# Two-layer mixer of attention, retention and convolution with squared-ReLU MLP

A Trainium2 kernel in Tile, and a series of changes to it. Each change is traced through the code, then its result is given.

Each layer normalizes the tokens, mixes them by attention, retention and gated convolution, and then runs a squared-ReLU feed-forward with residuals. Every large matmul goes through `mm3`, which sums three float32r products of high and low parts in PSUM. `FeedUp` computes the up-projection by a Strassen-Winograd scheme: `early` does part of it during the mixer's epilogue, and `rest` loops over eight column groups `q`, with the sums `t1` to `t4` and the quarter `b22` split once, just before the loop or at `q == 0`, into `rows[3]` to `rows[7]` and the results stored to `fd`. `feed_down` takes the blocks that `rest` returns in `order` and runs the same scheme for the down-projection. Blocks come from pools with one slot per name, and the framework orders engines and DMAs by the overlapping reads and writes it traces.

## The inputs

The reference program's inputs, by name, type and shape:

~~~text
x: float32 [1, 1024, 1024]
norm_mix_pre: float32 [2, 1024]
norm_mix_post: float32 [2, 1024]
norm_mlp_pre: float32 [2, 1024]
norm_mlp_post: float32 [2, 1024]
w_in: float32 [2, 1024, 3200]
attn_rel_bias: float32 [2, 6, 257]
conv_w: float32 [2, 31, 256]
conv_b: float32 [2, 256]
conv_ln_g: float32 [2, 256]
conv_ln_b: float32 [2, 256]
w_out: float32 [2, 1024, 1024]
w_up: float32 [2, 1024, 4096]
w_down: float32 [2, 4096, 1024]
~~~

## The kernel

This version passes the check below. Parts that the changes do not touch are left out, as marked.

~~~python
from contextlib import ExitStack
import numpy as np
import concourse.bass as bass
import concourse.tile as tile
from concourse import mybir
from concourse._compat import with_exitstack
F32 = mybir.dt.float32
F32R = mybir.dt.float32r
AF = mybir.ActivationFunctionType
ALU = mybir.AluOpType
PSUM = bass.MemoryType.PSUM
DRAM = bass.MemoryType.DRAM
P = 128
S = 1024
D = 1024
NT = S // P
KT = D // P
DEPTH = 2
FF = 4096
HEADS = 6
CK = 31
BIG = 1e30
EPS = 1e-6
LAG = 100
LEFTS = [0, 4, 1, 5, 2, 6, 3, 7]
OFF = 2
GAMMA = [1.0 - 2.0 ** (-5 - h) for h in range(HEADS)]
# ... lines 28 to 49 left out
):
    nc = tc.nc
    const = ctx.enter_context(tc.tile_pool(name="const", bufs=1))
    dram = ctx.enter_context(tc.tile_pool(name="dram", bufs=1, space=DRAM))
    small = ctx.enter_context(tc.tile_pool(name="small", bufs=4))
    bpool = ctx.enter_context(tc.tile_pool(name="bpool", bufs=1))
    places = {"d": [0, 1], "s": [2, 3], "r": [4, 5], "o": [6], "t": [7]}
    pools, banks = {}, {}
    def open_psum(order, n):
# ... lines 59 to 62 left out
        for i in order:
            pools[i] = tc.alloc_tile_pool(name=f"psum{i}", bufs=1, space=PSUM, reuse_waits="tile",
                                          side="left" if i < 2 else "right")
            got.append([pools[i].tile([P, 1024 // n], F32, name=f"pb{n}_{i}_{j}") for j in range(n)])
        return got
    STACKS = ([0, 1], [3, 2])
    def as_banks():
        for order in STACKS:
            for i, pair in zip(order, open_psum(order, 2)):
                banks[2 * i], banks[2 * i + 1] = pair
    def as_pairs(which):
        return [pair[0] for pair in open_psum(STACKS[which], 1)]
    as_banks()
    ctx.callback(lambda: [pools[i].release() for i in (1, 0, 2, 3)])
    def bank(tag):
        i = places[tag][0]
        places[tag].append(places[tag].pop(0))
        return banks[i]
    ring = ["d", "s", "r"]
    def dense_bank():
        ring.append(ring.pop(0))
        return bank(ring[-1])
    class Block:
        def __init__(self, pool, name, stays):
            self.pool, self.name, self.stays = pool, name, stays
        def tile(self, dt=F32):
            return self.pool.tile([P, 2048], dt, name=self.name)
    kept = [Block(bpool, f"kb{i}", True) for i in range(13)]
    kblock = Block(bpool, "kk", True)
    class Double:
        def __init__(self, name):
            self.name = name
        def tile(self):
            return bpool.tile([P, 4096], F32, name=self.name)
        def two(self):
            t = self.tile()
            return t[:, 0:2048], t[:, 2048:4096]
    doubles = Double("ma"), Double("mb")
    def quad(b):
        return b.rearrange("p (a n) -> p a n", a=4)
    def halves(b):
        return [b[:, 1024 * i:1024 * i + 1024] for i in range(2)]
    def load_const(src, shape, name):
        t = const.tile(shape, F32, name=name)
        nc.sync.dma_start(out=t, in_=src)
        return t
    nhalf = const.tile([P, 2], F32, name="nhalf")
    nc.gpsimd.memset(nhalf, -0.5)
    class Weights:
        def __init__(self, blocks):
            self.raw, self.n = quad(blocks[0].tile()), 0
            self.hi, self.lo = [[quad(b.tile(F32R)) for b in blocks[i:i + 2]] for i in (1, 3)]
# ... lines 115 to 125 left out
    def rstd_of(ss, n, width, scale, eps):
        ms = small.tile([P, n], F32, name=f"ms{n}")
        nc.gpsimd.tensor_scalar(
            out=ms, in0=ss, scalar1=scale / width, scalar2=scale * eps, op0=ALU.mult, op1=ALU.add
        )
        r = small.tile([P, n], F32, name=f"rstd{n}")
        nc.gpsimd.tensor_tensor(out=r, in0=ms, in1=nhalf[:, :n], op=ALU.pow)
        return r
    def mm3(ps, a_hi, a_lo, b_hi, b_lo, first, last, more=False):
        nc.tensor.matmul(ps, lhsT=a_hi, rhs=b_hi, start=first, stop=False, skip_group_check=more)
        nc.tensor.matmul(ps, lhsT=a_hi, rhs=b_lo, start=False, stop=False, skip_group_check=more)
        nc.tensor.matmul(ps, lhsT=a_lo, rhs=b_hi, start=False, stop=last, skip_group_check=more)
    class HT:
        def __init__(self, blocks):
            self.h = [[quad(blocks[2 * i + j].tile(F32R)) for j in range(2)] for i in range(2)]
            self.l = [[quad(blocks[4 + 2 * i + j].tile(F32R)) for j in range(2)] for i in range(2)]
        def hi(self, half, k):
            return self.h[half][k // 4][:, k % 4, :]
        def lo(self, half, k):
            return self.l[half][k // 4][:, k % 4, :]
        def put(self, half, j, cs, ps):
            hi, lo = self.h[half][j][:, :, cs], self.l[half][j][:, :, cs]
            nc.scalar.copy(hi, ps)
            nc.vector.tensor_tensor(out=lo, in0=ps, in1=hi.bitcast(F32), op=ALU.subtract)
    class Quarters:
        def __init__(self, blocks):
            self.raw = {(j, n): blocks[2 * j + n].tile() for j in range(2) for n in range(2)}
            self.parts = {j: [quad(blocks[4 + 2 * j + i].tile(F32R)) for i in range(2)] for j in range(2)}
            self.t2 = None
        def put(self, half, j, cs, ps):
            raw = quad(self.raw[j, half])[:, :, cs]
            nc.scalar.copy(raw, ps)
            if half == 0:
# ... lines 159 to 161 left out
            else:
                t1 = quad(self.raw[0, 0])[:, :, cs]
                out, sub = (t1, t1) if j == 0 else (quad(self.t2)[:, :, cs], t1)
                nc.vector.tensor_tensor(out=out, in0=raw, in1=sub, op=ALU.subtract)
    def square_sum(ss, t, junk):
        nc.scalar.activation(out=junk, in_=t, func=AF.Square, accum_out=ss)
    def load_x(t, x_src, epool, parts=1, xt=None):
        if xt is None:
            xt = epool.tile([P, D], F32, name="xt")
        n = D // parts
        for c in range(parts):
            nc.sync.dma_start(out=xt[:, c * n:(c + 1) * n], in_=x_src[t * P:(t + 1) * P, c * n:(c + 1) * n])
        return xt
    def prenorm(t, xt, h, gpre, ht, lag, parts=1):
        n = D // parts
        ss = small.tile([P, parts], F32, name=f"ss{parts}")
        for c in range(parts):
            square_sum(ss[:, c:c + 1], xt[:, c * n:(c + 1) * n], h[:, c * n:(c + 1) * n])
        if parts > 1:
            r = rstd_sum(ss)
        else:
            r = rstd_of(ss, 1, float(D), 1.0, EPS)
        for c in range(parts):
            cs = slice(c * n, (c + 1) * n)
            nc.vector.scalar_tensor_tensor(out=h[:, cs], in0=xt[:, cs], scalar=r, in1=gpre[:, cs],
                                           op0=ALU.mult, op1=ALU.mult)
        if lag is None:
            return
        turn_tile(t, h, ht, lag)
    def turn_tile(t, h, ht, lag=0):
        half, tl = divmod(t, 4)
        for j in range(2):
            with tc.high_priority(offset=-lag):
                ps = bank("ot"[j]).rearrange("p (a b) -> p a b", b=P)
                for i in range(4):
                    k = 4 * j + i
                    nc.tensor.transpose(out=ps[:, i, :], in_=h[:, k * P:(k + 1) * P], identity=ident)
            ht.put(half, j, slice(tl * P, (tl + 1) * P), ps)
    def rstd_sum(ss):
        ms = small.tile([P, 1], F32, name="ms2h")
        nc.vector.tensor_scalar(out=ms, in0=ss[:, 0:1], scalar1=ss[:, 1:2], scalar2=1.0 / D,
                                op0=ALU.add, op1=ALU.mult)
        nc.vector.tensor_scalar_add(ms, ms, EPS)
        r = small.tile([P, 1], F32, name="rstd2h")
        nc.gpsimd.tensor_tensor(out=r, in0=ms, in1=nhalf[:, 0:1], op=ALU.pow)
        return r
    def residual(t, xt, zs, ss, gpost, x_dst, pool=None):
        for c in range(2):
            cs = slice(c * 512, (c + 1) * 512)
            eng = nc.gpsimd if c == 0 and pool is None else nc.vector
            zg = zs[c] if pool is None else pool[:, cs]
            eng.tensor_tensor(out=zg, in0=zs[c], in1=gpost[:, cs], op=ALU.mult)
            zs[c] = zg
        r = rstd_sum(ss)
        for c in range(2):
            cs = slice(c * 512, (c + 1) * 512)
            nc.vector.scalar_tensor_tensor(out=xt[:, cs], in0=zs[c], scalar=r, in1=xt[:, cs],
                                           op0=ALU.mult, op1=ALU.add)
            nc.sync.dma_start(out=x_dst[t * P:(t + 1) * P, cs], in_=xt[:, cs])
    def load_gain(pool, src, l, name, g=None):
        if g is None:
            g = pool.tile([P, D], F32, name=name, bufs=1)
        nc.sync.dma_start(out=g, in_=src[l:l + 1, :].broadcast_to([P, D]))
        return g
    class Groups(dict):
        def pop(self, key):
            got = dict.pop(self, key)
            return got if isinstance(got[0], tuple) and len(got[0]) == 2 and not isinstance(got[0][1], int) else load_group(got)
    groups = Groups()
    def load_group(srcs):
        return [weights.load(s, n) for s, n in srcs]
    def prep(key, srcs):
        if key not in groups:
            groups[key] = srcs
    def prep_now(key):
        groups[key] = load_group(groups[key])
    IN_GROUPS = [(0, 384), (384, 512), (896, 512), (1408, 256), (1664, 512), (2176, 512), (2688, 512)]
    IN_ORDER = [0, 1, 2, 3, 0, 4, 5, 6]
    def prep_in(l, g):
        c0, n = IN_GROUPS[IN_ORDER[g]]
        prep(("in", l, g), [(w_in[l, k * P:(k + 1) * P, c0:c0 + n], n) for k in range(KT)])
    KORD = [3, 4, 5, 6, 7, 0, 1, 2]
    def prep_out(l, c):
        prep(("out", l, c), [(w_out[l, k * P:(k + 1) * P, c * 512:(c + 1) * 512], 512) for k in KORD])
    def sub(eng, out, a, b):
        eng.tensor_tensor(out=out, in0=a, in1=b, op=ALU.subtract)
    def add(eng, out, a, b):
        eng.tensor_tensor(out=out, in0=a, in1=b, op=ALU.add)
    def parts_of(raw, hi, lo):
        nc.scalar.copy(hi, raw)
        nc.vector.tensor_tensor(out=lo, in0=raw, in1=hi.bitcast(F32), op=ALU.subtract)
        return hi, lo
    class FeedUp:
        def __init__(self, l, quarters, wb, fd):
            self.l, self.quarters, self.wb, self.fd = l, quarters, wb, fd
            self.wring = None
        def split(self, raw, block):
            hi, lo = [quad(h) for h in halves(block.tile(F32R))]
            return parts_of(raw, hi, lo)
        def fetch(self, raw, j, q):
            r = quad(raw)
            nc.sync.dma_start(out=r, in_=w_up[self.l, j * 512:(j + 1) * 512, q * 512:(q + 1) * 512]
                              .rearrange("(a p) c -> p a c", p=P))
            return r
        def weights_a(self):
            self.mixa = doubles[0].two()
            self.quarters.t2 = self.mixa[0]
            self.r = [self.fetch(self.mixa[1], 0, 0)]
            self.w1 = self.split(self.r[0][:, :, 0:256], self.wb[0])
        def weights_b(self):
            self.kraw = kblock.tile()
            self.r.append(self.fetch(self.kraw, 1, 0))
        def early(self, pairs):
            wb, self.z, self.y = self.wb, *pairs
            self.u = [halves(x) for x in doubles[1].two()]
            first, second = self.quarters.parts[0], self.quarters.parts[1]
            tmp = quad(wb[1].tile())
            for j in range(2):
                nc.sync.dma_start(out=tmp[:, :, 256 * j:256 * j + 256],
                                  in_=w_up[self.l, j * 512:(j + 1) * 512, 512:768].rearrange("(a p) c -> p a c", p=P))
            self.product(self.z, self.w1, first)
            nc.scalar.copy(self.u[0][0], self.z)
            v1 = self.split(tmp[:, :, 0:256], wb[2])
            yield
            self.product(self.y, v1, first)
            nc.scalar.copy(self.u[1][0], self.y)
            w2 = self.split(self.r[1][:, :, 0:256], wb[4])
            v2 = self.split(tmp[:, :, 256:512], wb[3])
            yield
            for i, (ps, w) in enumerate(((self.z, w2), (self.y, v2))):
                self.product(ps, w, second, True)
                self.square(self.u[i][1], ps)
        def product(self, ps, w, rhs, more=False):
            for k in range(4):
                for f in range(2):
                    fs = slice(f * P, (f + 1) * P)
                    mm3(ps[:, 512 * f:512 * f + 512], w[0][:, k, fs], w[1][:, k, fs], rhs[0][:, k, :], rhs[1][:, k, :],
                        k == 0 and not more, k == 3, more)
        def square(self, x, src=None):
            nc.scalar.activation(out=x, in_=x if src is None else src, func=AF.Relu)
            nc.scalar.activation(out=x, in_=x, func=AF.Square)
        def rest(self, hb, fb, pairs):
            R, V, G, wb = self.quarters.raw, nc.vector, nc.gpsimd, self.wb
            x, d = pairs[1], pairs[0]
            a, b, c = self.y, x, self.z
            rows = {1: self.quarters.parts[0], 2: self.quarters.parts[1]}
            product, square = self.product, self.square
            t1, t2, t3, t4, b22 = R[0, 0], self.quarters.t2, R[0, 1], R[1, 0], R[1, 1]
            def moving_part(i, raw, hi, lo):
                rows[i] = parts_of(quad(raw), quad(hi.tile(F32R)), quad(lo.tile(F32R)))
            def moving(i):
                if i == 7:
                    sub(V, t3, b22, t3)
                moving_part(i, *{6: (t2, fb[0], fb[1]), 7: (t3, fb[2], fb[3]), 5: (t1, fb[4], fb[6]),
                                 4: (t4, hb[1], hb[3]), 3: (b22, hb[0], wb[1])}[i])
            ring = [wb[2], wb[0], wb[3]]
            s1, s2 = [quad(h) for h in halves(fb[5].tile())]
            raws = [wb[4], self.mixa[1], kblock]
            def turn(ring):
                ring.append(ring.pop(0))
                return ring[-1]
            def load(q):
                out = []
                for j in range(2):
                    t = turn(raws)
                    out.append(self.fetch(t.tile() if isinstance(t, Block) else t, j, q))
                return out
            def quarters_of(r):
                return [r[j][:, :, 256 * f:256 * f + 256] for j in range(2) for f in range(2)]
            def weights_of(i, r):
                a11, a21, a12, a22 = quarters_of(r)
                return self.split({1: a11, 2: a12, 3: a12, 4: a22, 5: s1, 6: s2, 7: a21}[i], turn(ring))
            def stationary_sums(r):
                a11, a21, a12, a22 = quarters_of(r)
                add(G, s1, a21, a22)
                sub(G, s2, s1, a11)
                sub(G, a21, a11, a21)
            def last_sum(r):
                a11, a21, a12, a22 = quarters_of(r)
                sub(G, a12, a12, s2)
            def keep(kind, q, x):
                nc.sync.dma_start(out=self.fd[kind, q], in_=x)
            r = self.r
            stationary_sums(r)
            moving(5)
            u3, q21 = halves(self.mixa[0])
            for q in range(8):
                u2, q11 = self.u[q % 2]
                if q > 1:
                    product(a, weights_of(1, r), rows[1])
                    nc.scalar.copy(u2, a)
                if q == 0:
                    w = weights_of(5, r)
                    moving(6)
                    product(d, w, rows[5])
                w = weights_of(6, r)
                if q == 0:
                    moving(7)
                product(b, w, rows[6])
                add(V, u2, b, u2)
                if q > 1:
                    product(a, weights_of(2, r), rows[2], True)
                    square(q11, a)
                last_sum(r)
                keep(0, q, q11)
                if q == 0:
                    sub(V, t4, t4, t2)
                else:
                    product(d, weights_of(5, r), rows[5])
                add(V, u3, d, u2)
                w = weights_of(7, r)
                if q == 0:
                    moving(3)
                product(c, w, rows[7])
                add(V, u3, c, u3)
                square(u3)
                keep(3, q, u3)
                w = weights_of(3, r)
                if q == 0:
                    moving(4)
                    own = halves(hb[2].tile())
                product(d, w, rows[3], True)
                q12, f1 = own
                add(V, q12, d, u2)
                square(q12)
                w = weights_of(4, r)
                product(c, w, rows[4], True)
                if q < 7:
                    r = load(q + 1)
                    stationary_sums(r)
                add(V, q21, c, u2)
                square(q21)
                keep(1, q, q21)
                add(G, f1, q12, u3)
                keep(4, q, f1)
                sub(G, u2, f1, q11)
                keep(5, q, u2)
                sub(G, q12, q11, q12)
                keep(6, q, q12)
                sub(G, q11, q21, u2)
                keep(2, q, q11)
            order = [raws[0], *hb[4:6], fb[0], fb[1], *hb[6:8], fb[4], fb[5], fb[6], raws[1], fb[2], fb[3], ring[0],
                     hb[0], wb[1], ring[1], hb[1], hb[3], ring[2], raws[2], hb[2]]
            return [b for b in order if isinstance(b, Block)]
    def feed_down(l, free, fd, x_src, x_dst, last, pairs):
        V = nc.vector
        free = list(free)
        def take(dt=F32):
            b = free.pop(0)
            return b, b.tile(dt)
        def give(*blocks):
            free.extend(blocks)
        KIND = {1: 0, 2: 1, 3: 2, 4: 3, 5: 4, 6: 5, 7: 6}
        SEQ = [1, 6, 2, 5, 7, 3, 4]
        def load_f(i, g):
            b, raw = take()
            nc.sync.dma_start(out=raw.rearrange("p (g n) -> p g n", g=2),
                              in_=fd[KIND[i], 2 * g:2 * g + 2].rearrange("g p n -> p g n"))
            return b, raw
        def load_w(g, j, n):
            b, raw = take()
            q = quad(raw)
            for h in range(2):
                r0 = g * 1024 + h * 512 + j * 256
                nc.sync.dma_start(out=q[:, 2 * h:2 * h + 2, :], in_=w_down[l, r0:r0 + 256, n * 512:(n + 1) * 512]
                                  .rearrange("(a p) c -> p a c", p=P))
            return b, raw
        def product(ps, f, w, more):
            for t in range(4):
                o = ps[t // 2][:, 512 * (t % 2):512 * (t % 2) + 512]
                ts = slice(t * P, (t + 1) * P)
                for k in range(4):
                    mm3(o, f[0][:, k, ts], f[1][:, k, ts], w[0][:, k, :], w[1][:, k, :], k == 0 and not more, k == 3, more)
        def stage(raw):
            (bh, hi), (bl, lo) = take(F32R), take(F32R)
            return parts_of(quad(raw), quad(hi), quad(lo)), (bh, bl)
        NG = 4
        steps = [(g, i) for g in range(NG) for i in SEQ]
        G, fst, wst = {}, {}, {}
        def prepare(n):
# ... lines 442 to 444 left out
            if i == 1:
                G.update({name: load_w(g, j, k) for name, j, k in (("11", 0, 0), ("12", 0, 1), ("22", 1, 1), ("21", 1, 0))})
                raw = G["11"]
            elif i == 6:
                G["t2"] = raw = take()
                sub(V, G["11"][1], G["12"][1], G["11"][1])
                sub(V, raw[1], G["22"][1], G["11"][1])
                sub(V, G["12"][1], G["22"][1], G["12"][1])
            elif i == 4:
                raw = G["21"]
                sub(V, raw[1], raw[1], G["t2"][1])
                give(G["t2"][0])
            else:
                raw = {2: G["21"], 5: G["11"], 7: G["12"], 3: G["22"]}[i]
# ... lines 459 to 467 left out
        for n, (g, i) in enumerate(steps):
# ... lines 469 to 472 left out
            ps = first if i in (1, 2, 7, 4) else second
            product(ps, fst[n][0], wst[n][0], i in (2, 3, 4))
            give(*wst.pop(n)[1], *fst.pop(n)[1])
            name = {1: "u", 6: "u", 2: "c11", 5: "c22", 7: "c22", 3: "c12", 4: "c21"}[i]
            if name not in acc:
                if name == "u":
                    ublock, acc["u"] = take()
                elif name == "c11":
                    acc["c11"], acc["c12"] = doubles[0].two()
                elif name == "c22":
                    acc["c21"], acc["c22"] = doubles[1].two()
            if name not in begun:
                begun.add(name)
                for h in range(2):
                    nc.scalar.copy(halves(acc[name])[h], ps[h])
            else:
                for h in range(2):
                    add(V, halves(acc[name])[h], ps[h], halves(acc[name])[h])
            if g == NG - 1 and i == 6:
                for name in ("c12", "c21", "c22"):
# ... lines 493 to 496 left out
        gains, bufs = mine[0].tile(), [h for b in mine[1:5] for h in halves(b.tile())]
        gpost = load_gain(None, g_mlp_post, l, "gpost", halves(gains)[0])
        ht = hb = wb = None
        if not last:
            gpre = load_gain(None, g_mix_pre, l + 1, "gpre", halves(gains)[1])
            mykept = [b for b in free if b.stays and b is not kblock]
            assert len(mykept) == len(kept), (len(mykept), len(free))
# ... lines 504 to 508 left out
        for t in range(NT):
            cs = slice(512 * (t % 4), 512 * (t % 4) + 512)
            z = [acc[name][:, cs] for name in (("c11", "c12") if t < 4 else ("c21", "c22"))]
            xt, h = bufs[2 * (t % 4)], bufs[2 * (t % 4) + 1]
            ss = small.tile([P, 2], F32, name="sss", bufs=NT)
            for c in range(2):
                square_sum(ss[:, c:c + 1], z[c], h[:, c * 512:(c + 1) * 512])
            load_x(t, x_src, None, 1, xt)
            residual(t, xt, z, ss, gpost, x_dst, h if last and t >= NT - 2 else None)
            if not last:
                prenorm(t, xt, h, gpre, ht, LAG)
        return hb, wb, ht
    ht = HT(kept[0:8])
    with tc.tile_pool(name="epi0", bufs=3, reuse_waits="tile") as epool:
        for t in range(NT):
            parts = 2 if t < 2 else 1
            xt = load_x(t, x_in, epool, parts)
            if t == 0:
                gpre = load_gain(epool, g_mix_pre, 0, "gpre")
                ident = load_const(c_ident, [P, P], "ident")
            if t == 1:
                prep_in(0, 0)
                prep_now(("in", 0, 0))
            h = epool.tile([P, D], F32, name="h")
            prenorm(t, xt, h, gpre, ht, 0, parts)
    cos = load_const(c_cos, [P, NT, 32], "cos")
    sin = load_const(c_sin, [P, NT, 32], "sin")
    dec = load_const(c_dec, [P, 3, NT, 4], "dec")
    tri = load_const(c_tri, [P, P], "tri")
    far = const.tile([P, 384], mybir.dt.bfloat16, name="far")
# ... lines 539 to 542 left out
    for l in range(DEPTH):
        x_mid = dram.tile([S, D], F32, name=f"x_mid{l}")
        x_nxt = out if l == DEPTH - 1 else dram.tile([S, D], F32, name=f"x_nxt{l}")
        with tc.tile_pool(name=f"mx{l}", bufs=1, reuse_waits="tile") as mp:
            mix = [b.tile().rearrange("p (t k b) -> p t k b", t=4, b=P) for b in doubles]
            kT = [None, *halves(kblock.tile())]
            V = mp.tile([P, NT, 384], F32, name="V")
            U = mp.tile([P, HEADS, 256], F32, name="U")
            vf = V.rearrange("p t c -> p (t c)")
            z0 = {t: kT[1 + i // 2][:, 512 * (i % 2):512 * (i % 2) + 512] for i, t in enumerate(LEFTS[:4])}
            z0.update({t: vf[:, 512 * i:512 * i + 512] for i, t in enumerate(LEFTS[4:])})
            z1 = U.rearrange("p h c -> p (h c)").rearrange("p (z c) -> p z c", z=3)
            sss = [small.tile([P, 2], F32, name="sss", bufs=NT) for _ in range(NT)]
            split = {}
            def out_split(t, kh, mq, alloc):
                if (t, kh) not in split:
                    src = mix[t // 4][:, t % 4, mq * kh:mq * kh + mq, :]
                    mh, ml = alloc()
                    nc.scalar.copy(mh, src)
                    nc.vector.tensor_tensor(out=ml, in0=src, in1=mh.bitcast(F32), op=ALU.subtract)
                    split[t, kh] = mh, ml
                return split[t, kh]
            def out_steps(wt, c, t, z, mq, alloc, tag=None):
                ps = bank(tag) if tag else dense_bank()
                for kh in range(KT // mq):
                    mh, ml = out_split(t, kh, mq, alloc)
                    if kh + 1 < KT // mq:
                        out_split(t, kh + 1, mq, alloc)
                    split.pop((t, kh))
                    for i in range(mq):
                        k = mq * kh + i
                        yield lambda: mm3(ps, mh[:, i, :], ml[:, i, :], wt[k][0], wt[k][1], k == 0, k == KT - 1)
                nc.scalar.copy(z, ps)
                square_sum(sss[t][:, c:c + 1], ps, ps)
            mixer(tc, l, locals_=dict(
                dram=dram, small=small, ident=ident, cos=cos, sin=sin, dec=dec, tri=tri,
                far=far, rel_bias=rel_bias, conv_w=conv_w, conv_p=conv_p, mm3=mm3, rstd_of=rstd_of,
                bank=bank, dense_bank=dense_bank, groups=groups, prep_in=prep_in, prep_out=prep_out, ht=ht, mix=mix,
                mp=mp, kT=kT, V=V, U=U, out_split=out_split, out_steps=out_steps, z0=z0,
            ))
            with tc.tile_pool(name=f"oe{l}", bufs=2, reuse_waits="tile") as epool:
                gpost = load_gain(mp, g_mix_post, l, "ks0", vf[:, 2048:3072])
                gpre = load_gain(mp, g_mlp_pre, l, "ks0")
                quarters = Quarters(hblocks)
                wt = groups.pop(("out", l, 1))
                turns = ["ks1", "ks2"]
                def right_part():
                    turns.reverse()
                    t = mp.tile([P, 2, 4, P], F32R, name=turns[0])
                    return t[:, 0], t[:, 1]
                fd = dram.tile([7, 8, P, 1024], F32, name=f"fd{l}")
                up = FeedUp(l, quarters, wblocks, fd)
                ring[:] = ["s", "r", "d"]
                normed = {}
                def finish(t, z):
                    xt = load_x(t, x_cur, epool)
                    residual(t, xt, z, sss[t], gpost, x_mid)
                    normed[t] = epool.tile([P, D], F32, name="h")
                    prenorm(t, xt, normed[t], gpre, quarters, None, 2 if t == 7 else 1)
                with tc.manual_schedule(engines={mybir.EngineType.PE}):
                    for t in range(NT):
                        z = [z0[t], z1[:, t % 3, :]]
                        for step in out_steps(wt, 1, t, z[1], 4, right_part):
                            step()
                        if t >= 2:
                            turn_tile(t - 2, normed.pop(t - 2), quarters)
                        if t == 4:
                            up.weights_a()
                        if t == 6:
                            up.weights_b()
                        finish(t, z)
                    early = up.early(as_pairs(0))
                    for t in (6, 7):
                        next(early)
                        turn_tile(t, normed.pop(t), quarters)
                    for _ in early:
                        pass
        with tc.tile_pool(name=f"ff{l}", bufs=1, reuse_waits="tile") as fpool:
            fb = [Block(fpool, f"fb{i}", False) for i in range(7)]
            late = as_pairs(1)
            order = up.rest(hblocks, fb, late)
            pairs = [up.y, late[1], up.z, late[0]]
            last = l == DEPTH - 1
            hblocks, wblocks, ht = feed_down(l, order, fd, x_mid, x_nxt, last, pairs)
        x_cur = x_nxt
def mixer(tc, l, locals_):
    nc = tc.nc
    L = locals_
    dram, small, ident = L["dram"], L["small"], L["ident"]
    cos, sin, dec, tri, far = L["cos"], L["sin"], L["dec"], L["tri"], L["far"]
    mm3, rstd_of, groups, prep_in, prep_out = L["mm3"], L["rstd_of"], L["groups"], L["prep_in"], L["prep_out"]
    ht, mix, bank, dense_bank = L["ht"], L["mix"], L["bank"], L["dense_bank"]
    mp, kT, V, U = L["mp"], L["kT"], L["V"], L["U"]
    with ExitStack() as late:
        cpool = tc.alloc_tile_pool(name=f"cv{l}", bufs=2, reuse_waits="tile")
        wk = None
        rb = cpool.tile([HEADS, 384], F32, name="rb", bufs=1)
        nc.vector.memset(rb, 0.0)
        nc.sync.dma_start(out=rb[:, 0:257], in_=L["rel_bias"][l])
        rbf = small.tile([HEADS, 1], F32, name="rbf")
        nc.vector.tensor_copy(rbf, rb[:, 256:257])
        nc.vector.tensor_scalar(
            out=rb[:, 0:257], in0=rb[:, 0:257], scalar1=rbf, scalar2=-1.0, op0=ALU.subtract, op1=ALU.mult
        )
        ext = dram.tile([HEADS, 384], F32, name=f"ext{l}")
        nc.sync.dma_start(out=ext, in_=rb)
        for h in range(HEADS):
            e = ext[h:h + 1, 1:384]
            nc.sync.dma_start(out=U[:, h, :], in_=bass.AP(tensor=e.tensor, offset=e.offset, ap=[[1, P], [1, 256]]))
        nc.gpsimd.memset(U[0:64, :, 0:64], BIG)
        cw = mp.tile([P, 2, CK], F32, name="cw")
        nc.sync.dma_start(out=cw, in_=L["conv_w"][l])
        cp = mp.tile([P, 2, 3], F32, name="cp")
# ... lines 656 to 658 left out
        ypad = [cpool.tile([P, CK - 1 + S], F32, name=f"ypad{b}", bufs=1) for b in range(2)]
        for b in range(2):
            nc.gpsimd.memset(ypad[b][:, 0:CK - 1], 0.0)
        def rows(k, half):
            return mix[half][:, :, k, :]
        def v4(ap):
            return ap.rearrange("p (a b) -> p a b", b=P)
        def units_T(wt, cts, half):
            ps = [dense_bank() for _ in cts]
            for k in range(KT):
                for j, ct in enumerate(cts):
                    mm3(ps[j], wt[k][0][:, ct * P:(ct + 1) * P], wt[k][1][:, ct * P:(ct + 1) * P],
                        ht.hi(half, k), ht.lo(half, k), k == 0, k == KT - 1)
            return ps
        def units_N(wt, n, ts):
            ps = [dense_bank() for _ in ts]
            for k in range(KT):
                for j, t in enumerate(ts):
                    half, tl = divmod(t, 4)
                    mm3(ps[j][:, :n], ht.hi(half, k)[:, tl * P:(tl + 1) * P], ht.lo(half, k)[:, tl * P:(tl + 1) * P],
                        wt[k][0][:, :n], wt[k][1][:, :n], k == 0, k == KT - 1)
            return ps
        keys = {}
        def split_keys(p, src, cs):
            if p not in keys:
                t = [mp.tile([P, S], F32R, name=f"ks{i}") for i in range(3)]
# ... lines 685 to 697 left out
        class Att:
            def __init__(self, p, i):
                self.p, self.i = p, i
                self.j0 = max(0, i - 4)
                self.nk = (i - self.j0 + 1) * P
                self.sb, self.mn, self.rden = [None, None], [None, None], [None, None]
                self.o = None
            def queries(self):
                q = mix[self.i // 4][:, self.i % 4, 5 + self.p, :]
                self.qs = wk.tile([P, 2, P], F32R, name="qs")
                for hh in range(2):
                    hs, ls = slice(64 * hh, 64 * hh + 64), slice(64 - 64 * hh, 128 - 64 * hh)
                    nc.scalar.copy(self.qs[hs, hh, :], q[hs, :])
                    nc.vector.tensor_tensor(out=self.qs[ls, hh, :], in0=q[hs, :],
                                            in1=self.qs[hs, hh, :].bitcast(F32), op=ALU.subtract)
            def scores(self, c):
# ... lines 714 to 727 left out
                for hh in range(2):
                    h = 2 * p + hh
                    if self.sb[hh] is None:
                        self.sb[hh] = wk.tile([P, 640], F32, name="sb", bufs=5)
                        self.mn[hh] = small.tile([P, 2], F32, name="mn")
# ... lines 733 to 738 left out
                    if c:
                        den = small.tile([P, 1], F32, name="den")
                        nc.scalar.activation(out=sb[:, 0:nk], in_=sb[:, 0:nk], func=AF.Exp, scale=-1.0,
                                             bias=mn[:, 1:2], accum_out=den)
                        self.rden[hh] = small.tile([P, 1], F32, name="rden", bufs=6)
                        nc.vector.reciprocal(out=self.rden[hh], in_=den)
            def turn(self, hh, c):
                nj = self.nk // P
                b0, b1 = ((0, min(nj, 3)), (3, nj))[c]
                if b0 >= b1:
                    return
                sb = self.sb[hh]
                pps = bank("t")
                for j in range(b0, b1):
                    nc.tensor.transpose(out=pps[:, (j - b0) * P:(j - b0 + 1) * P],
                                        in_=sb[:, j * P:(j + 1) * P], identity=ident)
                (nc.vector.tensor_copy if c == hh else nc.scalar.copy)(
                    sb[:, b0 * P:b1 * P], pps[:, 0:(b1 - b0) * P])
            def values(self, hh):
# ... lines 758 to 760 left out
                if hh == 0:
                    self.o = wk.tile([P, P], F32, name="att_o", bufs=3)
# ... lines 763 to 766 left out
                nc.vector.tensor_scalar(out=self.o[:, 64 * hh:64 * hh + 64], in0=ops, scalar1=self.rden[hh],
                                        scalar2=None, op0=ALU.mult)
            def out(self):
                ops = bank("o")[:, 0:P]
                nc.tensor.transpose(out=ops, in_=self.o, identity=ident)
                nc.scalar.copy(mix[self.i // 4][:, self.i % 4, 5 + self.p, :], ops)
        def conv_taps(b, half):
            steps = []
            acc = rows(b, half)
            def tap(k):
                src = v4(ypad[b][:, half * 512 + k:half * 512 + k + 512])
                if k == 0:
                    nc.vector.tensor_scalar(out=acc, in0=src, scalar1=cw[:, b, 0:1], scalar2=cp[:, b, 0:1],
                                            op0=ALU.mult, op1=ALU.add)
                else:
                    nc.vector.scalar_tensor_tensor(out=acc, in0=src, scalar=cw[:, b, k:k + 1], in1=acc,
                                                   op0=ALU.mult, op1=ALU.add)
# ... lines 784 to 786 left out
        def conv_post(t):
# ... lines 788 to 790 left out
            st = small.tile([P, 6], F32, name="cst")
            mv = small.tile([P, 2], F32, name="cmv")
# ... lines 793 to 795 left out
            buf = wk.tile([P, 640], F32, name="sb", bufs=5)
# ... lines 797 to 810 left out
        state = [mp.tile([P, P], F32, name=f"state{p}") for p in range(3)]
        for p in range(3):
            nc.gpsimd.memset(state[p], 0.0)
        def ret_a(p, t, ps):
            qk0 = wk.tile([P, 256], F32, name="qk0", bufs=1)
            v = wk.tile([P, P], F32, name="rv", bufs=1)
            th = wk.tile([P, P], F32, name="rth", bufs=2)
# ... lines 818 to 824 left out
            ra = wk.tile([P, 4, 2, 32], F32, name="ra", bufs=1)
            rbt = wk.tile([P, 4, 2, 32], F32, name="rbt", bufs=1)
# ... lines 827 to 834 left out
        def ret_turn(p, t, qk, v, sg):
            tps = bank("r")[:, 0:256]
            for b in range(2):
                nc.tensor.transpose(out=tps[:, b * P:(b + 1) * P], in_=qk[:, b * P:(b + 1) * P], identity=ident)
            qkT = wk.tile([P, 256], F32, name="qkT", bufs=1)
            nc.scalar.copy(qkT, tps)
            return p, t, qk, v, sg, qkT
        def ret_scores(p, t, qk, v, sg, qkT):
            sps = [bank("r")[:, 0:P] for _ in range(2)]
            for hh in range(2):
                hs = slice(64 * hh, 64 * hh + 64)
                nc.tensor.matmul(sps[hh], lhsT=qkT[hs, P:2 * P], rhs=qkT[hs, 0:P], start=True, stop=True)
            sc = wk.tile([P, 256], F32, name="rsc", bufs=1)
            for hh in range(2):
                nc.vector.tensor_tensor(out=sc[:, hh * P:(hh + 1) * P], in0=sps[hh], in1=tri, op=ALU.mult)
            return p, t, qk, v, sg, qkT, sc
        def ret_values(p, t, qk, v, sg, qkT, sc):
# ... lines 852 to 856 left out
            y = wk.tile([P, P], F32, name="ry", bufs=2)
# ... lines 858 to 867 left out
            st = small.tile([P, 2, 6], F32, name="rst")
            mv = small.tile([P, 2, 2], F32, name="rmv")
# ... lines 870 to 880 left out
        def ret_out(p, t, y):
            ops = bank("r")[:, 0:P]
            nc.tensor.transpose(out=ops, in_=y, identity=ident)
            nc.scalar.copy(mix[t // 4][:, t % 4, 2 + p, :], ops)
        def nxt(g):
            if g + 1 < 8:
                prep_in(l, g + 1)
            else:
                prep_out(l, 0)
            return groups.pop(("in", l, g))
        def v_units(wt, ts):
            for t0 in ts:
                for j, ps in enumerate(units_N(wt, 384, (t0, t0 + 1))):
                    nc.scalar.copy(V[:, t0 + j, :], ps[:, :384])
        v_units(nxt(0), (0, 2))
        wt = nxt(1)
        for half in range(2):
            for b in range(2):
                pg, pa = units_T(wt, (2 * b, 2 * b + 1), half)
                th = cpool.tile([P, 512], F32, name="gth")
# ... lines 901 to 905 left out
        def run_taps(n):
            for _ in range(min(n, len(taps))):
                taps.pop(0)()
        def qk_units(wt, cts, half, p):
            pq, pk = units_T(wt, cts, half)
            nc.scalar.mul(rows(5 + p, half), v4(pq), -0.125)
            cs = slice(half * 512, (half + 1) * 512)
            if p == 0:
                for op in split_keys(0, pk, cs):
                    op()
            else:
                nc.scalar.copy(kT[p][:, cs], pk)
# ... lines 918 to 929 left out
        wk = late.enter_context(tc.tile_pool(name=f"wk{l}", bufs=2, reuse_waits="tile"))
        atts = [Att(p, i) for p in range(3) for a in range(4) for i in (a, a + 4)]
        rets = [(p, t) for p in range(3) for t in range(NT)]
        N = len(rets)
# ... lines 934 to 947 left out
            def step(at, fn, m, lim=N):
                if 0 <= m < lim:
                    c.append((at, lambda: fn(m)))
            def upd(fn):
                def go(m):
                    parts[m] = fn(*parts[m])
                return go
# ... lines 955 to 981 left out
        def left_part():
            t = wk.tile([P, 640], F32R, name="sb", bufs=5)[:, 0:512].rearrange("p (a k b) -> p a k b", a=2, b=P)
            return t[:, 0], t[:, 1]
        def left_steps(i):
            if i == 0:
                prep_out(l, 1)
                wts["out"] = groups.pop(("out", l, 0))
            return L["out_steps"](wts["out"], 0, LEFTS[i], L["z0"][LEFTS[i]], 2, left_part, "d" if i < 2 + OFF else None)
        def run_iteration(n):
            dense = ret_dense(n) if n < N else left_steps(n - N)
# ... lines 992 to 1008 left out
def _constants():
    inv = (1.0 / (np.float32(10000.0) ** np.linspace(0.0, 1.0, 32, dtype=np.float32))).astype(np.float32)
    ang = np.arange(S, dtype=np.float32)[:, None] * inv[None, :]
    cos = np.cos(ang.astype(np.float64)).astype(np.float32)
    sin = np.sin(ang.astype(np.float64)).astype(np.float32)
    cos = cos.reshape(NT, P, 32).transpose(1, 0, 2)
    sin = sin.reshape(NT, P, 32).transpose(1, 0, 2)
    i = np.arange(P, dtype=np.float64)
    step = i[:, None] + P * np.arange(NT) + 1.0
    dec = np.zeros((P, 3, NT, 4))
    for h in range(HEADS):
        p, hh = divmod(h, 2)
        dec[:, p, :, hh] = GAMMA[h] ** step
        dec[:, p, :, 2 + hh] = 0.125 * GAMMA[h] ** -step
    tri = i[:, None] <= i[None, :]
    c = lambda a: np.ascontiguousarray(a, dtype=np.float32)
    return dict(c_ident=np.eye(P, dtype=np.float32), c_cos=c(cos), c_sin=c(sin), c_dec=c(dec),
# ... lines 1026 to 1037 left out
_ORDER = ["x", "norm_mix_pre", "norm_mix_post", "norm_mlp_pre", "norm_mlp_post", "w_in", "attn_rel_bias",
          "conv_w", "conv_p", "w_out", "w_up", "w_down",
          "c_ident", "c_cos", "c_sin", "c_dec", "c_tri"]
def kernel(**inputs):
# ... lines 1042 to 1052 left out
    for name in _ORDER:
        v = np.ascontiguousarray(a[name])
        arrays[f"in_{name}_dram"] = v
        args.append(nc.dram_tensor(f"in_{name}_dram", v.shape, mybir.dt.from_np(v.dtype), kind="ExternalInput").ap())
    args.append(nc.dram_tensor("out_0_dram", (S, D), F32, kind="ExternalOutput").ap())
# ... lines 1058 to 1062 left out
~~~

## The check

Each version is built for the chip and then run in the instruction-level simulator with its race detector on. The run must end, and the outputs must be finite and agree with the reference within bounds. A version can fail by a data race (a PSUM bank conflict among them), a semaphore race, a deadlock, NaN or inf, wrong values, a read of memory that it has not written, or a refusal by the build. The simulator fills memory that was never written with NaN and refuses most reads of bytes that still belong to an earlier tile. Tile gives a tile its slot at its first write; tiles of one tag take their slots in the order in which the code first writes them, while other ready work may be reordered; a deadlock over slots is found when the kernel is built.

## Change 1, to the kernel above

~~~diff
--- before.py
+++ after.py
@@ -364,10 +364,10 @@
                     square(q11, a)
                 last_sum(r)
                 keep(0, q, q11)
+                w = weights_of(5, r)
                 if q == 0:
-                    sub(V, t4, t4, t2)
-                else:
-                    product(d, weights_of(5, r), rows[5])
+                    moving(7)
+                product(d, w, rows[5])
                 add(V, u3, d, u2)
                 w = weights_of(7, r)
                 if q == 0:
@@ -598,7 +598,7 @@
                     xt = load_x(t, x_cur, epool)
                     residual(t, xt, z, sss[t], gpost, x_mid)
                     normed[t] = epool.tile([P, D], F32, name="h")
-                    prenorm(t, xt, normed[t], gpre, quarters, None, 2 if t == 7 else 1)
+                    prenorm(t, xt, normed[t], gpre, quarters, None)
                 with tc.manual_schedule(engines={mybir.EngineType.PE}):
                     for t in range(NT):
                         z = [z0[t], z1[:, t % 3, :]]
~~~

In `rest`, block `q == 0` drops `sub(V, t4, t4, t2)` and, after `keep(0, q, q11)`, runs `weights_of(5, r)`, `moving(7)` and `product(d, w, rows[5])`; `prenorm` takes its default `parts` for every `t` in `finish`. Two things are to be checked: whether `t3` holds `b22` minus its original contents when the `rows[7]` that `product` reads is formed, and whether `t4` holds its difference with `t2` when `moving(4)` splits it.

`t3` is `R[0, 1]`, and `sub(V, t3, b22, t3)` writes over its own input. Call the stored quarter x. At `q == 0` the first `moving(7)` follows `w = weights_of(6, r)` and leaves b22 - x in `t3`. `product(b, w, rows[6])` does not read it. The added `moving(7)` subtracts again: b22 - (b22 - x) = x. `moving_part` then takes `fb[2]` and `fb[3]` anew, whose earlier tiles no product has read, and rebinds `rows[7]` to the split of x. `product(c, w, rows[7])` reads that pair for all eight `q`, so `u3` and `q21`, which are both built on `c`, are wrong.

`t4` is `R[1, 0]`. The deleted `sub(V, t4, t4, t2)` was its only subtraction, and the sole arithmetic branch of `moving` is the one for `i == 7`. `moving(4)` therefore splits the plain quarter, and `product(c, w, rows[4], True)` adds a second wrong term to `c`. The `rows[7]` fault is met first, because its product stands before `moving(4)`. The feed-forward output is wrong.

Verdict: it gives wrong values.

Result: the version gave wrong values.

~~~text
output 0 (1, 1024, 1024): relative error 1.177e+00 (under 2e-2 is asked for); farthest at (0, 636, 179): -33.63889694213867 for 57.84946060180664
~~~

## Change 2, to the kernel above

~~~diff
--- before.py
+++ after.py
@@ -343,20 +343,16 @@
                 nc.sync.dma_start(out=self.fd[kind, q], in_=x)
             r = self.r
             stationary_sums(r)
-            moving(5)
+            moving(6)
             u3, q21 = halves(self.mixa[0])
             for q in range(8):
                 u2, q11 = self.u[q % 2]
                 if q > 1:
                     product(a, weights_of(1, r), rows[1])
                     nc.scalar.copy(u2, a)
-                if q == 0:
-                    w = weights_of(5, r)
-                    moving(6)
-                    product(d, w, rows[5])
                 w = weights_of(6, r)
                 if q == 0:
-                    moving(7)
+                    moving(5)
                 product(b, w, rows[6])
                 add(V, u2, b, u2)
                 if q > 1:
@@ -364,10 +360,11 @@
                     square(q11, a)
                 last_sum(r)
                 keep(0, q, q11)
+                w = weights_of(5, r)
                 if q == 0:
+                    moving(7)
                     sub(V, t4, t4, t2)
-                else:
-                    product(d, weights_of(5, r), rows[5])
+                product(d, w, rows[5])
                 add(V, u3, d, u2)
                 w = weights_of(7, r)
                 if q == 0:
@@ -598,7 +595,7 @@
                     xt = load_x(t, x_cur, epool)
                     residual(t, xt, z, sss[t], gpost, x_mid)
                     normed[t] = epool.tile([P, D], F32, name="h")
-                    prenorm(t, xt, normed[t], gpre, quarters, None, 2 if t == 7 else 1)
+                    prenorm(t, xt, normed[t], gpre, quarters, None)
                 with tc.manual_schedule(engines={mybir.EngineType.PE}):
                     for t in range(NT):
                         z = [z0[t], z1[:, t % 3, :]]
~~~

For `q == 0` the product with `rows[6]` now precedes the one with `rows[5]`, with the `moving` calls reordered to match, and the last `prenorm` in `finish` runs in one part. Two things are to be checked: whether `t2` is fully read by `moving(6)` and the `t4` subtraction before `u3` is written over `mixa[0]`, and whether `t1` is split by `moving(5)` before `moving(3)` takes `hb[0]`.

`t2` is `self.mixa[0]`, columns 0 to 2047, and `u3` is its columns 0 to 1023. `moving(6)` stands before the loop, and the copy and subtraction in `parts_of` read all of `t2` into `fb[0]` and `fb[1]`. `sub(V, t4, t4, t2)` stands before `product(d, w, rows[5])`. The first write over `t2` is `add(V, u3, d, u2)`, after that product, and `q21` is written only after `moving(4)`. These accesses share bytes of one tile, so the add waits for all three earlier reads.

`t1` is `R[0, 0]`, which is the tile of `hb[0]`. Its last readers are the two instructions of `moving(5)`, placed after `weights_of(6, r)`. `moving(3)` comes after `weights_of(7, r)`; its tile of `hb[0]` has one slot and waits for the release of `t1`, which needs nothing later.

`rows[6]` and `rows[5]` are bound before the products that name them, and `moving(7)` and the `t4` subtraction each run once. With `parts` 1, `prenorm` takes the same mean through `rstd_of`.

Verdict: it passes the check.

Result: the version passed the check.

## Change 3, to the kernel above

~~~diff
--- before.py
+++ after.py
@@ -364,10 +364,11 @@
                     square(q11, a)
                 last_sum(r)
                 keep(0, q, q11)
+                w = weights_of(5, r)
                 if q == 0:
+                    moving(7)
                     sub(V, t4, t4, t2)
-                else:
-                    product(d, weights_of(5, r), rows[5])
+                product(d, w, rows[5])
                 add(V, u3, d, u2)
                 w = weights_of(7, r)
                 if q == 0:
~~~

After `keep(0, q, q11)`, every `q` now runs `weights_of(5, r)` and `product(d, w, rows[5])`, and `q == 0` also calls `moving(7)` there before the `t4` subtraction. Two things are to be checked: whether `d` holds exactly one product with `rows[5]` when it is added into `u3`, and whether `t3` holds `b22` minus its original contents when the `rows[7]` that `product` reads is formed.

`product` passes `k == 0 and not more` as `first`, and `mm3` hands it to `start`. Each `ps[:, 512 * f:512 * f + 512]` is 512 fp32 values, one 2 KiB bank. The PSUM page of the Trainium skill says that a group's first matmul clears the bank's written bits and overwrites. Both calls of `product(d, w, rows[5])` at `q == 0` have `more` false, so the second replaces the first. Between them `last_sum(r)` writes only `a12`, and `s1` and `rows[5]` are unchanged. `d` holds one product.

`t3` starts as `R[0, 1]`; call it x. The kernel already calls `moving(7)` at `q == 0` after `w = weights_of(6, r)`, and `sub(V, t3, b22, t3)` leaves b22 - x. The added call runs the same line on that result: b22 - (b22 - x) = x. `moving_part` takes `fb[2]` and `fb[3]` again and rebinds `rows[7]` to the split of x. `product(c, w, rows[7])` follows and reads this pair for every `q`. `c` carries the wrong product into `u3` and `q21`, and so into the values that `keep` stores.

Verdict: it gives wrong values.

Result: the version gave wrong values.

~~~text
output 0 (1, 1024, 1024): relative error 1.172e+00 (under 2e-2 is asked for); farthest at (0, 636, 179): -33.58953094482422 for 57.84946060180664
~~~

## Change 4, on top of change 2

~~~diff
--- before.py
+++ after.py
@@ -312,10 +312,12 @@
             def moving(i):
                 if i == 7:
                     sub(V, t3, b22, t3)
-                moving_part(i, *{6: (t2, fb[0], fb[1]), 7: (t3, fb[2], fb[3]), 5: (t1, fb[4], fb[6]),
+                elif i == 4:
+                    sub(V, t4, t4, t2)
+                moving_part(i, *{6: (t2, fb[0], fb[1]), 7: (t3, fb[2], fb[3]), 5: (t1, fb[5], fb[6]),
                                  4: (t4, hb[1], hb[3]), 3: (b22, hb[0], wb[1])}[i])
             ring = [wb[2], wb[0], wb[3]]
-            s1, s2 = [quad(h) for h in halves(fb[5].tile())]
+            s1, s2 = [quad(h) for h in halves(fb[4].tile())]
             raws = [wb[4], self.mixa[1], kblock]
             def turn(ring):
                 ring.append(ring.pop(0))
@@ -363,7 +365,6 @@
                 w = weights_of(5, r)
                 if q == 0:
                     moving(7)
-                    sub(V, t4, t4, t2)
                 product(d, w, rows[5])
                 add(V, u3, d, u2)
                 w = weights_of(7, r)
~~~

The change moves `sub(V, t4, t4, t2)` from the `q == 0` branch before `product(d, w, rows[5])` into `moving(4)`, and exchanges `fb[4]` and `fb[5]` between `s1`/`s2` and `rows[5]`. Two things are to be checked: whether all of `t2` in `mixa[0]` still holds its original sum when `moving(4)` reads it, and whether `feed_down` takes `fb[4]` and `fb[5]` in an order their last readers allow.

`t2` is `self.mixa[0]`, 2048 columns, and `u3, q21 = halves(self.mixa[0])` gives its two halves of 1024. The only subtraction for `t4` now stands in `moving(4)`. Before that call, block `q == 0` runs `add(V, u3, d, u2)`, then `add(V, u3, c, u3)` after `product(c, w, rows[7])`, then `square(u3)`. All three write columns 0 to 1023, and the subtraction reads those bytes after them. Columns 0 to 1023 of `t4` therefore lose the squared `u3` where the sum `t2` was meant. Columns 1024 to 2047 are right, because `add(V, q21, c, u2)` comes later. In `quad` form, `k` 0 and 1 of `rows[4]` are wrong, and `product(c, w, rows[4], True)` reads them for all eight `q`. `q21` is wrong in each.

`s1` and `s2` lie in `fb[4]`. Their last reads at `q == 7` are in `weights_of(5, r)` and `last_sum(r)`. `fb[5]` is last read by `product(d, w, rows[5])`, just after. `order` names `fb[4]` and then `fb[5]`, and all these readers are traced before `feed_down`, so no wait closes a circle.

Verdict: it gives wrong values.

Result: the version gave wrong values.

~~~text
output 0 (1, 1024, 1024): relative error 8.710e-01 (under 2e-2 is asked for); farthest at (0, 492, 635): 37.29413986206055 for -54.377586364746094
~~~

## Change 5, on top of change 2

~~~diff
--- before.py
+++ after.py
@@ -312,10 +312,10 @@
             def moving(i):
                 if i == 7:
                     sub(V, t3, b22, t3)
-                moving_part(i, *{6: (t2, fb[0], fb[1]), 7: (t3, fb[2], fb[3]), 5: (t1, fb[4], fb[6]),
+                moving_part(i, *{6: (t2, fb[0], fb[1]), 7: (t3, fb[2], fb[3]), 5: (t1, fb[5], fb[6]),
                                  4: (t4, hb[1], hb[3]), 3: (b22, hb[0], wb[1])}[i])
             ring = [wb[2], wb[0], wb[3]]
-            s1, s2 = [quad(h) for h in halves(fb[5].tile())]
+            s1, s2 = [quad(h) for h in halves(fb[4].tile())]
             raws = [wb[4], self.mixa[1], kblock]
             def turn(ring):
                 ring.append(ring.pop(0))
~~~

The change exchanges two blocks in `rest`: `moving(5)` writes its high part into `fb[5]`, and `s1` and `s2` become the halves of `fb[4]`. Two things are to be checked: whether `s1`/`s2` and both parts of `rows[5]` stay in separate blocks through their last use at `q == 7`, and whether the returned `order` lets `feed_down` take `fb[4]` and `fb[5]` without a circular wait.

`fb[4].tile()` is called once in `rest`, and `stationary_sums(r)` writes both halves before the loop and again in each of the seven trips with `q < 7`. Apart from `sub(G, s2, s1, a11)` there, the readers are `weights_of(6, r)`, `last_sum(r)` and `weights_of(5, r)`. `moving(5)` is called once, at `q == 0`, and takes `fb[5]` and `fb[6]`; `product(d, w, rows[5])` reads them in all eight trips. The other entries of the map in `moving` name `fb[0]` to `fb[3]` and blocks of `hb` and `wb`. The three blocks have three names, each with a slot of 8192 bytes per partition, and F32 and F32R are equally wide. They stay separate through `q == 7`.

Seven calls of `load` turn `raws` 14 times, so it ends as `kblock`, `wb[4]`, `self.mixa[1]`. In the filtered `order`, `fb[4]`, `fb[5]` and `fb[6]` stand at indices 7, 8 and 9. At `q == 7` the last read of `s1` is in `weights_of(5, r)`, and `product(d, w, rows[5])` follows it. `rest` is traced whole before `feed_down`, so a first write there waits only on earlier instructions. No circle can form.

Verdict: it passes the check.

Result: the version passed the check.

## Change 6, to the kernel above

~~~diff
--- before.py
+++ after.py
@@ -312,10 +312,10 @@
             def moving(i):
                 if i == 7:
                     sub(V, t3, b22, t3)
-                moving_part(i, *{6: (t2, fb[0], fb[1]), 7: (t3, fb[2], fb[3]), 5: (t1, fb[4], fb[6]),
+                moving_part(i, *{6: (t2, fb[0], fb[1]), 7: (t3, fb[2], fb[3]), 5: (t1, fb[5], fb[6]),
                                  4: (t4, hb[1], hb[3]), 3: (b22, hb[0], wb[1])}[i])
             ring = [wb[2], wb[0], wb[3]]
-            s1, s2 = [quad(h) for h in halves(fb[5].tile())]
+            s1, s2 = [quad(h) for h in halves(fb[4].tile())]
             raws = [wb[4], self.mixa[1], kblock]
             def turn(ring):
                 ring.append(ring.pop(0))
~~~

In `rest`, the high part of `rows[5]` goes into `fb[5]` where it used `fb[4]`, and `s1` and `s2` go into `fb[4]` where they used `fb[5]`. Two things are to be checked: whether each of `fb[4]` and `fb[5]` has a single owner from its first write to its last read in `rest`, and whether the unchanged `order` suits the blocks' release in `feed_down`.

`s1` and `s2` are the two 1024-column halves of one tile of `fb[4]`. `stationary_sums(r)` writes them first, before the loop, and rewrites them in place for the next `q`. They are read by `weights_of(5, r)`, `weights_of(6, r)` and `last_sum(r)`. `moving(5)`, also before the loop and called once, makes the only tile of `fb[5]`: `nc.scalar.copy` fills it, the subtraction in `parts_of` reads it, and the product with `rows[5]` reads it in all eight trips. No other line of `rest` calls `.tile()` on either block. Both are [P, 2048] of 4-byte elements, so each content fits its new block. Each block has one owner.

`take` pops the front of `free`, and `order` puts `fb[4]`, `fb[5]` and `fb[6]` next to each other. At `q == 7` `stationary_sums` is skipped; `last_sum(r)` reads `s2`, `weights_of(5, r)` reads `s1`, and then `product` reads `fb[5]` and `fb[6]`. That is the listed sequence. All these readers precede the first instruction of `feed_down`, so its first writes wait only on work that needs nothing from them.

Verdict: it passes the check.

Result: the version passed the check.

## Change 7, on top of change 6

~~~diff
--- before.py
+++ after.py
@@ -312,6 +312,8 @@
             def moving(i):
                 if i == 7:
                     sub(V, t3, b22, t3)
+                elif i == 4:
+                    sub(V, t4, t4, t2)
                 moving_part(i, *{6: (t2, fb[0], fb[1]), 7: (t3, fb[2], fb[3]), 5: (t1, fb[5], fb[6]),
                                  4: (t4, hb[1], hb[3]), 3: (b22, hb[0], wb[1])}[i])
             ring = [wb[2], wb[0], wb[3]]
~~~

The change adds a branch to `moving` that runs `sub(V, t4, t4, t2)` for `i == 4` just before `moving_part` splits `t4`. Two things are to be checked: whether `t4` equals its original contents minus `t2` once all subtractions before that split have run, and whether `mixa[0]` still holds `t2` in both halves, `u3` and `q21`, when `moving(4)` reads it.

`t4` starts as `R[1, 0]`; call it x. In the version it starts from, the `q == 0` branch after `keep(0, q, q11)` already runs `sub(V, t4, t4, t2)`, which leaves x - t2, the value `rows[4]` needs. The diff does not touch that line. Later in the same trip, `moving(4)` runs the subtraction a second time, with whatever `mixa[0]` then holds, and only afterwards does `moving_part` split `t4` into `hb[1]` and `hb[3]`. Two subtractions precede the split where one is meant.

`t2` and `halves(self.mixa[0])` are the same bytes. `add(V, u3, d, u2)`, `add(V, u3, c, u3)` and `square(u3)` have written columns 0 to 1023 by then, so that half of `t4` becomes x - t2 - u3. `q21` is first written by `add(V, q21, c, u2)`, after `moving(4)`, so columns 1024 to 2047 still hold `t2` and become x - 2·t2 in `t4`. Both halves of `rows[4]` are wrong. `product(c, w, rows[4], True)` adds them into `c` in all eight trips, and `q21` and what is built on it come out wrong.

Verdict: it gives wrong values.

Result: the version gave wrong values.

~~~text
output 0 (1, 1024, 1024): relative error 8.777e-01 (under 2e-2 is asked for); farthest at (0, 419, 364): -46.38563537597656 for 48.03937530517578
~~~

## Change 8, on top of change 6

~~~diff
--- before.py
+++ after.py
@@ -312,6 +312,8 @@
             def moving(i):
                 if i == 7:
                     sub(V, t3, b22, t3)
+                elif i == 4:
+                    sub(V, t4, t4, t2)
                 moving_part(i, *{6: (t2, fb[0], fb[1]), 7: (t3, fb[2], fb[3]), 5: (t1, fb[5], fb[6]),
                                  4: (t4, hb[1], hb[3]), 3: (b22, hb[0], wb[1])}[i])
             ring = [wb[2], wb[0], wb[3]]
@@ -364,10 +366,10 @@
                     square(q11, a)
                 last_sum(r)
                 keep(0, q, q11)
+                w = weights_of(5, r)
                 if q == 0:
-                    sub(V, t4, t4, t2)
-                else:
-                    product(d, weights_of(5, r), rows[5])
+                    moving(7)
+                product(d, w, rows[5])
                 add(V, u3, d, u2)
                 w = weights_of(7, r)
                 if q == 0:
~~~

The change moves `sub(V, t4, t4, t2)` into `moving(4)`, and after `keep(0, q, q11)` runs `weights_of(5, r)` and `product(d, w, rows[5])` for every `q`, with `moving(7)` between them at `q == 0`. Two things are to be checked: whether `t3` holds `b22` minus its original contents when the `rows[7]` that `product` reads is formed, and whether `mixa[0]` still holds `t2` when `moving(4)` reads it.

`t3` is `R[0, 1]`; call its stored content x. The version it starts from calls `moving(7)` at `q == 0` after `w = weights_of(6, r)`, and `sub(V, t3, b22, t3)` leaves b22 - x. The diff keeps that call and adds another after `keep(0, q, q11)`. The second subtraction gives b22 - (b22 - x) = x, and `rows[7]` is rebound to its split in `fb[2]` and `fb[3]`. `product(c, w, rows[7])` follows and reads it in all eight trips, so `c`, `u3` and `q21` are wrong. The repeated product with `rows[5]` has `more` false and restarts `d`, so it does no harm.

`mixa[0]` is both `t2` and the pair `u3`, `q21`. `moving(4)` comes after `add(V, u3, d, u2)`, `add(V, u3, c, u3)` and `square(u3)`, so columns 0 to 1023 of `t4` lose `u3` in place of `t2`. Columns 1024 to 2047 of `mixa[0]` still hold `t2`. This second fault spoils `rows[4]`. The `rows[7]` fault is met first, since its product precedes `moving(4)`.

Verdict: it gives wrong values.

Result: the version gave wrong values.

~~~text
output 0 (1, 1024, 1024): relative error 1.236e+00 (under 2e-2 is asked for); farthest at (0, 23, 417): -39.56104278564453 for 52.20992660522461
~~~
